# A change to a kernel

A Trainium2 kernel in raw Bass. Each change is traced through the code before it is run; then its result is given, and at the end why.

## The inputs

From the reference program:

~~~python
D_MODEL = 1024
BATCH = 1
SEQ = 512
DEPTH = 1
ATT_HEADS = 8
ATT_HEAD_DIM = 64
ATT_QK_WIDTH = ATT_HEADS * 2 * ATT_HEAD_DIM
ATT_V_WIDTH = ATT_HEADS * 2 * ATT_HEAD_DIM
ROPE_THETA = 10000.0
Q_BLOCK = 128
SSD_EXPAND = 2
SSD_INNER = SSD_EXPAND * D_MODEL
SSD_HEAD_DIM = 64
SSD_HEADS = SSD_INNER // SSD_HEAD_DIM
SSD_GROUPS = 8
SSD_HEADS_PER_GROUP = SSD_HEADS // SSD_GROUPS
SSD_STATE = 128
SSD_CONV = 4
SSD_CONV_CH = SSD_INNER + 2 * SSD_GROUPS * SSD_STATE
SSD_CHUNK = 128
IN_SPLITS = (ATT_QK_WIDTH, ATT_QK_WIDTH, ATT_V_WIDTH, SSD_INNER, SSD_CONV_CH, SSD_HEADS, D_MODEL, D_MODEL)
IN_COLS = sum(IN_SPLITS)
MOE_GROUPS = 8
MOE_EXPERTS_PER_GROUP = 8
MOE_EXPERTS = MOE_GROUPS * MOE_EXPERTS_PER_GROUP
MOE_TOP_K = 2
MOE_HIDDEN = 512
MOE_BLOCK = 128
NORM_EPS = 1e-6
SUBLN_EPS = 1e-5
SSD_NORM_EPS = 1e-5
HEAD_DIM = 64
N_MIX_HEADS = D_MODEL // HEAD_DIM
HEADS_PER_MIXER = N_MIX_HEADS // 4
GROUP_WIDTH = HEADS_PER_MIXER * HEAD_DIM
MOBA_BLOCK = 256
EPS = 1e-6
def setup_inputs(seed=0):
    out = dict(first_inputs(seed))
    for name, value in second_inputs(seed + 1).items():
        if name != "x":
            out[name + "_2"] = value
    return out
def setup_inputs(seed=0):
    import zlib
    import numpy as np
    out = dict(_drawn_inputs(seed))
    spreads = {}
    factors = {'ssd_norm_w': 3.169,
     'lambda_q1': 6.254,
     'subln_w': 3.484,
     'b_group_router': 4.834,
     'b_expert_router': 6.423,
     'attn_norm_g_2': 2.747,
     'moba_q_g_2': 8.0,
     'moba_k_g_2': 8.0,
     'mla_qlat_g_2': 8.0,
     'mla_kvlat_g_2': 5.728,
     'mla_q_g_2': 8.0,
     'mla_k_g_2': 8.0,
     'dil_q_g_2': 8.0,
     'dil_k_g_2': 8.0,
     'swa_q_g_2': 8.0,
     'swa_k_g_2': 8.0,
     'group_out_g_2': 3.645,
     'mlp_norm_g_2': 3.672}
    for name, (base, spread) in spreads.items():
        noise = np.random.default_rng([zlib.crc32(name.encode()), seed]).standard_normal(out[name].shape)
        drawn = base * np.exp(spread * noise) if base else spread * noise
        out[name] = jnp.asarray(drawn.astype(out[name].dtype))
    for name, factor in factors.items():
        out[name] = (out[name] * factor).astype(out[name].dtype)
    return out
~~~

## The kernel

This version passes the check below. Parts that the changes do not touch are left out, as marked.

~~~python
from contextlib import ExitStack
import numpy as np
import concourse.bass as bass
from concourse import mybir
F32 = mybir.dt.float32
F32R = mybir.dt.float32r
I32 = mybir.dt.int32
U32 = mybir.dt.uint32
ALU = mybir.AluOpType
ACT = mybir.ActivationFunctionType
AX = mybir.AxisListType
MUL, ADD, SUB, MAX, MIN = ALU.mult, ALU.add, ALU.subtract, ALU.max, ALU.min
EQ, GE, GT, LE = ALU.is_equal, ALU.is_ge, ALU.is_gt, ALU.is_le
S = 512
D = 1024
NT = 4
RING = 3
# ... lines 18 to 33 left out
    at, n = {}, 0
    for name, rows in VECS:
        at[name] = n
# ... lines 37 to 44 left out
    at, n = {}, 0
    for name, cols in CONSTS:
        at[name] = (n, n + cols)
        n += cols
    return at, n
def constants():
    at, n = const_cols()
# ... lines 52 to 74 left out
    for tt in range(4):
# ... lines 76 to 83 left out
    ang = np.arange(512, dtype=np.float32)[:, None] * inv2[None, :]
# ... lines 85 to 106 left out
class Arena:
    def __init__(self, start, end):
        self.at, self.end = (start + 63) // 64 * 64, end
    def take(self, shape):
        at = self.at
        self.at = at + (int(np.prod(shape[1:])) * 4 + 63) // 64 * 64
        assert self.at <= self.end, (shape, self.at, self.end)
        return at
def merged(na, nb):
    ia = ib = 0
    while ia < na or ib < nb:
        if ia < na and (ib >= nb or ia * nb <= ib * na):
            yield 0, ia
            ia += 1
        else:
            yield 1, ib
            ib += 1
def block_at(n):
    if n < 24:
        return n // 3, 512, n % 3 * 128
# ... lines 127 to 134 stand in the diff
            yield "w_expert_gate", e
            yield "w_expert_up", e
# ... lines 137 to 147 left out
SEG = ((0, 8), (1184, 8), (1952, 6))
ONCE = (
    ("once_v", ("vcol", "vcols", "lam", "wdl", "dts", "dtm", "da", "wrt", "rex", "rw", "AS", "nov", "rb", "inc",
              "idx", "ovn")),
    ("once_a", ("ssq", "lame", "dtr", "dte", "ecm", "rexd", "rwd")),
# ... lines 153 to 159 stand in the diff
    ("x5", "ya", 32), ("gT", "yd", 32), ("gh", "yn", 32), ("gl", "sq2", 32), ("gT3", "r2", 32), ("gm3", "si", 48),
    ("gh3", "tn", 40), ("gl3", "tc", 40), ("xT3", "raw", 24), ("mth", "rope", 16), ("mtl", "perm", 16), ("q4",
# ... lines 162 to 175 stand in the diff
def build(nc, t, out):
    v, a, g, pe, sp = nc.vector, nc.scalar, nc.gpsimd, nc.tensor, nc.sync
    s = {name: nc.alloc_semaphore("s_" + name) for name in SEMS}
    base = {}
# ... lines 180 to 184 left out
    def at(event, n):
        return s[event], base.get(event, 0) + n
    vs, as_, gs = Steps(v, s["dve"]), Steps(a, s["act"]), Steps(g, s["pool"])
    low, high = nc.sbuf_base, nc.sbuf_usable_end
    PM = Arena(low, high)
    def sb(name, shape, dt=F32, stack=PM):
        return nc.alloc_sbuf_tensor_at(name, shape, dt, offset=stack.take(shape))
    def sbs(name, n, shape, stack, dt=F32):
        return [sb(f"{name}{i}", shape, dt, stack) for i in range(n)]
    def over(name, shape, dt, offset):
        return nc.alloc_sbuf_tensor_at(name, shape, dt, offset=offset)
    persist = ExitStack()
    banks = [persist.enter_context(nc.psum_tensor(f"ps{i}", [128, 512], F32)) for i in range(8)]
# ... lines 198 to 203 left out
    region_a = PM.at
# ... lines 205 to 207 left out
    attT = sb("attT", [128, 8, S])
    hTl = over("hTl", [128, 8, S], F32R, region_a)
    hbs = [over(f"hb{i}", [128, 8, 128], F32R, region_a + 16384 + i * 4096) for i in range(4)]
    ring_at = PM.at
    ring = sbs("ring", RING, [128, 4096], PM)
    ringr = [over(f"ringr{i}", [128, 4096], F32R, ring_at + i * 16384) for i in range(RING)]
    rows_at, nrow = vec_rows()
    vcol = sb("vcol", [128, nrow + 128])
    sc = sb("sc", [128, 512])
    st = sb("st", [128, 256])
    ovn = sb("ovn", [128, 16], I32)
    work0 = PM.at
    WK = Arena(work0, high)
# ... lines 221 to 227 left out
    ang = sb("ang", [128, S], F32, small)
    rn = sb("rn", [128, S], F32, small)
    def col(name, i=0):
        return vcol[:, rows_at[name] + i:rows_at[name] + i + 1]
# ... lines 232 to 248 left out
    WT = Arena(WK.at, high)
    WS = Arena(work0, WK.at)
# ... lines 251 to 260 left out
    Rs = sbs("R", 2, [128, 4, 128], WS)
    Es = sbs("E", 2, [128, 4, 128], WS)
    cbs = sbs("cbm", 2, [128, 128], WS)
    xds = sbs("xd", 2, [128, 3, 256], WS)
# ... lines 265 to 284 stand in the diff
    h2v = h2d.rearrange("(n p) d -> p n d", p=128)
    RA = Arena(region_a, region_a + 65536)
    WR = Arena(work0 + 16384, work0 + 32768)
# ... lines 288 to 290 left out
    L = sb("L", [128, NT, 72], F32, WR)
# ... lines 292 to 353 left out
    H3h, H3l = (sb(f"H3{i}", [128, 8, S], F32R, WN) for i in "hl")
    rels = sbs("relu", 2, [128, S], WN) + [cc("causal")]
    RC = Arena(region_a + 16384, region_a + 65536)
    MTh, MTl = (sb(f"MT{i}", [128, 8, S], F32R, RC) for i in "hl")
    N3 = sb("N3", [128, NT, D], F32, RC)
    UA = Arena(region_a, region_a + 65536)
    UUh, UUl = (sb(f"UU{i}", [128, 16, S], F32R, UA) for i in "hl")
    def wview(name, c0, n):
        return t[name].rearrange("a (k p) n -> p (a k) n", p=128)[:, :, c0:c0 + n]
    def eview(name, e):
        return t[name][0, e].rearrange("(p k) n -> p (k n)", p=128)
    mix = []
    for h in range(8):
        mix.append((512, [(j * 128, 128, wview("w_in", j * 1024 + h * 128, 128)) for j in range(3)]))
    for gr in range(8):
        mix.append((512, [(0, 256, wview("w_in", 5120 + gr * 256, 256)), (256, 128, wview("w_in", 7168 + gr * 128, 128)),
# ... lines 370 to 381 stand in the diff
    late = []
    for cols in COLS_2:
        late.append((sum(x[2] for x in cols), [(o, n, wview("w_in_2", c0, n)) for o, c0, n in cols]))
    for half in range(2):
        late.append((512, [(0, 512, wview("w_o_2", half * 512, 512))]))
    for part in range(2):
        for c0 in range(part * 4, part * 4 + 4):
            late.append((512, [(0, 512, wview("w_up_2", c0 * 512, 512))]))
        for kk in range(part * 4, part * 4 + 4):
# ... lines 391 to 393 left out
    mix_in, moe_in, late_in = [], [], []
    for i, (width, pieces) in enumerate(mix):
# ... lines 396 to 400 left out
    for c in range(len(late)):
        count[slot_names[4 + c % 3]] += 16 * len(late[c][1])
        late_in.append((s[slot_names[4 + c % 3]], count[slot_names[4 + c % 3]]))
    def mix_used(i):
        if i < 8:
            return at("proj", 3 * i + 3)
# ... lines 407 to 415 stand in the diff
        name, e = moe_names[m]
        return at(MOE_USED[name], e + 1)
    def late_used(c):
        if c < 5:
            return at("p2", 4 * c + 4)
        if c < 7:
            return at("wo2", 4 * (c - 5) + 4)
        part, k = divmod(c - 7, 8)
# ... lines 424 to 429 stand in the diff
        sp.dma_start(X[:, :, :], t["x"].rearrange("a (n p) d -> p (a n) d", p=128)).then_inc(s["x"], 16)
        for name, n in VECS:
            r0 = rows_at[name]
            if n < 0:
                for half in range(2):
                    sp.dma_start(vrow[r0:r0 + 1, half * 64:half * 64 + 64], t[name]).then_inc(s["vecs"], 16)
# ... lines 436 to 439 left out
            else:
                sp.dma_start(vrow[r0:r0 + n, :], t[name].rearrange("a (r c) -> (a r) c", c=128)).then_inc(s["vecs"], 16)
        sp.dma_start(crow[:, :], t["conv_w"].rearrange("a k (r c) -> (a k r) c", c=128)).then_inc(s["vecs"], 16)
        for i, (width, pieces) in enumerate(mix):
            if i >= RING:
                sp.wait_ge(*mix_used(i - RING))
            for c0, n, src in pieces:
# ... lines 447 to 461 stand in the diff
                sp.wait_ge(*at("lg", 4))
                sp.wait_ge(*at("h2d", 128))
            sp_moe(m)
    def sp_moe(m):
        sp.dma_start(slots[m % 9][:, :], moe[m]).then_inc(s[slot_names[m % 9]], 16)
    def sp_late(c):
        width, pieces = late[c]
        for c0, n, src in pieces:
# ... lines 470 to 478 left out
    def sp_overflow():
        ob = slots[0]
        used = None
        for name, e in moe_order(NOV):
# ... lines 483 to 485 left out
            src = t[name].rearrange("a e (p k) n -> p (a e) (k n)", p=128)[:, bass.ds(er, 1), :]
# ... lines 487 to 489 left out
        for tt in range(NT):
# ... lines 491 to 504 left out
    held = {}
    def bank(i):
        if i in held:
            pe.wait_ge(*held.pop(i))
        return banks[i]
# ... lines 510 to 513 left out
    def mm3(o, lhs, rhs, ks_, start=True, stop=True):
        for n, k in enumerate(ks_):
            (lh, ll), (rh, rl) = lhs(k), rhs(k)
            pe.matmul(o, lh, rh, start=start and n == 0, stop=False)
            pe.matmul(o, lh, rl, start=False, stop=False)
            m = pe.matmul(o, ll, rh, start=False, stop=stop and n == len(ks_) - 1)
        return m
# ... lines 521 to 526 left out
        held[7] = at("vcol", 1)
# ... lines 528 to 535 left out
        pe.wait_ge(*at("htl", 8))
    def pe_proj(n, part):
# ... lines 538 to 546 stand in the diff
            if n < 24:
                held[n % 2] = at("raw", n + 1)
            elif n < 72:
# ... lines 550 to 556 stand in the diff
        pe.matmul(b[:, :], cc("perm"), raws[j][:, :], start=True, stop=True).then_inc(s["perm"], 1)
        held[2] = at("rope", 2 * h + j + 1)
    def pe_values_turned(h):
        b = bank(2)
        pe.wait_ge(*at("raw", 3 * h + 3))
        pe_turn4(b, lambda k: raws[2][:, k * 128:k * 128 + 128]).then_inc(s["vT"], 1)
        held[2] = at("vv", h + 1)
# ... lines 564 to 566 left out
        if step in (4, 6):
# ... lines 568 to 628 left out
    def pe_group_turned(gr, i):
        src = (accs[0], accs[1], BTs[gr % 2], accs[0], accs[1])[i]
# ... lines 631 to 633 left out
        held[2] = at("tc", 5 * gr + i + 1)
    def pe_group(gr, step):
        j, half = divmod(step, 2)
        if step < 12:
            pe_proj(24 + 6 * gr + j, half)
        if half and j in (1, 2, 3, 5):
# ... lines 640 to 642 left out
    def pe_scan(gr, n):
        c = n - 3
        if 0 <= c < 4:
            q = 4 * gr + c
            ck = slice(c * 128, c * 128 + 128)
            b = bank(5)
            if c > 0:
                pe.wait_ge(*at("st", 3 * gr + c))
                pe.matmul(b[:, 256:512], CTs[gr % 2][:, ck], stas[(3 * gr + c - 1) % 3][:, :], start=True, stop=True)
            pe.wait_ge(*at("em", q + 1))
            pe.wait_ge(*at("xd", q + 1))
            for r in range(4):
                m = pe.matmul(b[:, r * 64:r * 64 + 64], Es[q % 2][:, r, :], xds[q % 2][:, 0, r * 64:r * 64 + 64],
                              start=True, stop=True)
            m.then_inc(s["yd"], 1)
            held[5] = at("ya", q + 1)
            if c < 3:
                b = bank(6)
                if c == 0:
                    pe.wait_ge(*at("tc", 5 * gr + 3))
                pe.matmul(b[:, 0:256], Bks[gr % 2][:, c, :], xds[q % 2][:, 1, :], start=True,
                          stop=True).then_inc(s["sp"], 1)
                held[6] = at("st", 3 * gr + c + 1)
        c = n - 1
        if 0 <= c < 4:
            q = 4 * gr + c
            ck = slice(c * 128, c * 128 + 128)
            b = bank(3)
            if c == 0:
                pe.wait_ge(*at("si", 6 * gr + 4))
            pe.matmul(b[:, 0:128], BTs[gr % 2][:, ck], CTs[gr % 2][:, ck], start=True, stop=True).then_inc(s["cb"], 1)
            held[3] = at("cbm", q + 1)
            b = bank(4)
            pe.wait_ge(*at("R", q + 1))
            pe.matmul(b[:, :], cc("gt"), Rs[q % 2][:, :, :].rearrange("p a b -> p (a b)"), start=True,
                      stop=True).then_inc(s["sg"], 1)
            held[4] = at("E", q + 1)
        if n == 8:
            for j in range(2):
                b = bank(7 - j)
# ... lines 683 to 727 stand in the diff
            if i == 0:
                pe.wait_ge(*at("x2", 2 * tt + 2))
            pe_turn4(b, lambda k: X2[:, tt, (i * 4 + k) * 128:(i * 4 + k) * 128 + 128]).then_inc(s["h2T"], 1)
            held[4 + i] = at("h2V", tt + 1) if i == 0 else at("h2A", tt + 1)
    def pe_logits(tt):
# ... lines 733 to 737 left out
        for k in range(8):
            m = pe.matmul(b[:, 0:72], H2T[:, k, tt * 128:tt * 128 + 128], wrt[:, k, :],
                          start=k == 0, stop=k == 7)
# ... lines 741 to 747 stand in the diff
                if tt == 0:
                    pe.wait_ge(*mix_in[34 + half])
# ... lines 750 to 755 stand in the diff
                if tt > 0 and half == 0:
# ... lines 757 to 765 left out
        for tt in range(NT):
            m = pe.matmul(b[0:64, 0:1], AS[:, tt, :], cc("ones")[:, 0:1], start=tt == 0, stop=tt == NT - 1)
        m.then_inc(s["cnt"], 1)
        held[3] = at("nov", 1)
        b = bank(0)
        pe.matmul(b[:, 0:256], cc("lt"), asf, start=True, stop=False)
        for tt in range(NT - 1):
# ... lines 773 to 776 left out
        held[0] = at("rb", 1)
# ... lines 778 to 781 left out
        held[2] = at("inc", 1)
# ... lines 783 to 786 left out
        held[1] = at("idx", 1)
    def pe_first():
        pe_start()
        for step in range(7):
            pe_head(0, step)
        for side, n in merged(49, 28):
# ... lines 793 to 796 left out
        for side, n in merged(16, 9):
# ... lines 798 to 803 left out
        for gr in range(7):
            for side, n in merged(13, 9):
                if side == 0:
# ... lines 807 to 814 stand in the diff
    def pe_experts(e0, e1, landed):
# ... lines 816 to 820 left out
        def up(e):
            pe.wait_ge(*at("e_xc", e + 1))
            for j in range(2):
                b = bank(2 + 2 * j + e % 2)
                w3, semaphore, value = landed(("w_expert_gate", "w_expert_up")[j], e)
# ... lines 826 to 834 left out
        def down(e):
# ... lines 836 to 843 left out
            w3, semaphore, value = landed("w_expert_down", e)
# ... lines 845 to 880 left out
        held[b_i] = at("t4V", i // 2 + 1) if i % 2 == 0 else at("t4A", i // 2 + 1)
# ... lines 882 to 970 left out
        tt, part = divmod(k, 4)
# ... lines 972 to 993 left out
    def pe_mlp():
        for part in range(2):
# ... lines 996 to 1007 left out
            for c in range(4):
                rec = 6 + 8 * part + c
                hi, lo = cols3(whs[rec % 2], 4, 1024), cols3(ringr[(1, 2, 0)[(5 + rec) % 3]], 4, 1024)
# ... lines 1011 to 1024 left out
    def pe_second():
        held.clear()
        for tt in range(NT):
# ... lines 1028 to 1048 left out
        for half in range(2):
            hi, lo = cols3(whs[half], 8, 512), cols3(ringr[(1, 2, 0)[(5 + half) % 3]], 8, 512)
            for tt in range(NT + half):
# ... lines 1052 to 1062 left out
                    held[4 + tt] = at("x4", 4 * half + tt + 1)
                if half and tt:
# ... lines 1065 to 1075 stand in the diff
        for tt in range(NT):
            m = a.activation(XN[:, tt, :], X[:, tt, :], ACT.Square, scale=1.0 / 32, accum_out=st[:, 8 + tt:9 + tt])
        m.then_inc(s["ssq"], 1)
        a.wait_ge(*at("vcols", 1))
        for k in range(8):
            a.wait_ge(*at("xT", k + 1))
            a.activation(hTh[:, k, :], banks[k][:, :], ACT.Copy, scale=col("norm_mix_w", k)).then_inc(s["hth"], 1)
# ... lines 1083 to 1096 left out
        if step in (0, 2, 4):
# ... lines 1098 to 1100 left out
        if step in (1, 3, 5):
# ... lines 1102 to 1146 left out
    def act_group_turned(gr, i):
# ... lines 1148 to 1150 left out
        if gr >= 2 and i == 0:
            a.wait_ge(*at("xd", 4 * gr - 4))
        if gr >= 2 and i == 2:
            a.wait_ge(*at("sp", 3 * gr - 3))
        if gr >= 2 and i == 3:
            a.wait_ge(*at("yz", 4 * gr - 4))
        a.copy(dst, banks[2][:, :].rearrange("p (a b) -> p a b", a=NT)).then_inc(s["tc"], 1)
# ... lines 1158 to 1164 stand in the diff
            a.wait_ge(*at("proj", n + 1))
            if m >= 2:
                a.wait_ge(*at("cv", m - 1))
            a.copy(us[m % 2][:, 4:516], banks[n % 2][:, :]).then_inc(s["u"], 1)
            acc = (accs[0], accs[1], BTs[gr % 2], CTs[gr % 2])[j]
            a.wait_ge(*at("cv", m + 1))
            a.activation(acc[:, :], acc[:, :], ACT.Silu).then_inc(s["si"], 1)
# ... lines 1172 to 1175 left out
        if half and j in (1, 2, 3, 5):
# ... lines 1177 to 1179 left out
    def act_scan(gr, n):
        if 0 <= n - 3 < 4:
            q = 4 * gr + n - 3
            a.wait_ge(*at("yz", q + 1))
            a.activation(yys[q % 2][:, 1, :], yys[q % 2][:, 0, :], ACT.Square, scale=1.0 / 16,
                         accum_out=st2s[q % 4][:, 0:1]).then_inc(s["sq2"], 1)
        if 0 <= n - 1 < 4:
            q = 4 * gr + n - 1
            a.wait_ge(*at("sg", q + 1))
            if q >= 2:
# ... lines 1190 to 1216 stand in the diff
                a.wait_ge(*at("h2T", 2 * tt))
                a.copy(H2T[:, 4:8, (tt - 1) * 128:tt * 128],
                       banks[5][:, :].rearrange("p (k c) -> p k c", k=4)).then_inc(s["h2A"], 1)
            if tt < NT:
                a.wait_ge(*at("x2", 2 * tt + 2))
                a.activation(H2[:, tt, :], X2[:, tt, :], ACT.Square, scale=1.0 / 32,
                             accum_out=st[:, 32 + tt:33 + tt]).then_inc(s["q3"], 1)
# ... lines 1224 to 1229 left out
    def act_first():
        act_start()
        for step in range(7):
            act_head(0, step)
        for side, n in merged(49, 28):
# ... lines 1235 to 1238 left out
        for side, n in merged(16, 9):
# ... lines 1240 to 1245 left out
        for gr in range(7):
            for side, n in merged(13, 9):
                if side == 0:
# ... lines 1249 to 1256 stand in the diff
    def act_experts(e0, e1):
        for e in range(e0, e1 + 1):
# ... lines 1259 to 1268 left out
    def act_hi2(b):
# ... lines 1270 to 1278 left out
        cs = slice(q * 2 * n, q * 2 * n + 2 * n)
        a.copy(h2bs[b % 4][:, 0:2 * n], ring[(1, 2, 0)[c % 3]][:, cs]).then_inc(s["hi2"], 1)
    def act_combine():
        for tt in range(NT):
# ... lines 1283 to 1285 left out
        for tt in range(NT):
# ... lines 1287 to 1367 left out
        for tt in range(NT):
# ... lines 1369 to 1372 left out
        tt, part = divmod(k, 4)
# ... lines 1374 to 1385 left out
    def act_wh(rec, q):
# ... lines 1387 to 1392 left out
        cs = slice(q * 1024, q * 1024 + 1024)
# ... lines 1394 to 1402 left out
        for half in range(2):
# ... lines 1404 to 1434 left out
    def act_second():
        act_combine()
        for c in range(5):
            act_project(c)
        attention_2(act_attention_2, act_mla)
# ... lines 1440 to 1450 stand in the diff
        v.tensor_copy(vcol[:, :], banks[7][:, 0:nrow + 128]).then_inc(s["vcol"], 1)
        v.wait_ge(*at("vcol", 1))
        v.tensor_scalar(col("subln_w"), col("subln_w"), 0.8, None, MUL)
# ... lines 1454 to 1459 left out
        for tt in range(NT):
# ... lines 1461 to 1484 left out
            v.tensor_scalar(dst[:, :], dst[:, :], -3.1415925, None, MAX).then_inc(s["ang"], 1)
# ... lines 1486 to 1496 left out
        v.tensor_tensor(dst[:, :], dst[:, :], raws[j][:, :], ADD).then_inc(s["rope"], 1)
    def dve_head(h, step):
        if step in (4, 6):
            dve_rope(h, step // 2 - 2)
        if step in (0, 2, 4):
# ... lines 1502 to 1563 left out
        j, half = divmod(step, 2)
# ... lines 1565 to 1576 left out
            v.scalar_tensor_tensor(acc, u[:, 1:513], conv_col(0, ch), acc, MUL, ADD).then_inc(s["cv"], 1)
    def dve_scan(gr, n):
# ... lines 1579 to 1584 left out
        if 0 <= c < 4:
            q, k = 4 * gr + c, 3 * gr + c
            y, xd, b = yys[q % 2], xds[q % 2], banks[5]
# ... lines 1588 to 1607 left out
            v.tensor_tensor(y[:, 0, :], y[:, 0, :], zss[gr % 2][:, c, :], MUL).then_inc(s["yz"], 1)
# ... lines 1609 to 1630 left out
        if 0 <= c < 4:
            q = 4 * gr + c
            v.wait_ge(*at("r2", q + 1))
            if gr >= 2 and c == 0:
# ... lines 1635 to 1666 stand in the diff
        v.wait_ge(*at("r3", tt + 1))
        v.scalar_tensor_tensor(L[:, tt, :], banks[6 + tt % 2][:, 0:72], st[:, 36 + tt:37 + tt], sc[:, o:o + 72], MUL,
                               ADD).then_inc(s["L"], 1)
    def dve_h2(tt):
        v.wait_ge(*at("r3", tt + 1))
# ... lines 1672 to 1684 left out
        for tt in range(NT + 1):
# ... lines 1686 to 1739 left out
        rank, eid, ovs, over_, hi, pos, blk = (s2k[:, i, :] for i in range(7))
# ... lines 1741 to 1788 left out
    def dve_first():
        dve_start()
        for step in range(7):
            dve_head(0, step)
        for side, n in merged(49, 28):
# ... lines 1794 to 1797 left out
        for side, n in merged(16, 9):
# ... lines 1799 to 1804 left out
        for gr in range(7):
            for side, n in merged(13, 9):
                if side == 0:
# ... lines 1808 to 1815 stand in the diff
    def dve_experts(e0, e1):
# ... lines 1817 to 1837 left out
    def dve_lo2(b):
        c, q = divmod(b, 4)
        n = late[c][0]
        cs = slice(q * 2 * n, q * 2 * n + 2 * n)
# ... lines 1842 to 1844 left out
    def dve_norm_turned(dsth, dstl, bufs, i0, tt, names, weights):
        done, out_, high_, low_ = names
        for i in range(2):
            u = bufs[(i0 + i) % len(bufs)]
            c0 = rows_at[weights] + i * 4
# ... lines 1850 to 1855 left out
        for i in range(2):
            u = bufs[(i0 + i) % len(bufs)]
            ks_, ts = slice(i * 4, i * 4 + 4), slice(tt * 128, tt * 128 + 128)
# ... lines 1859 to 1865 left out
        for tt in range(NT):
# ... lines 1867 to 1883 left out
        c0, n = SEG[si]
        o = si * 8
        sq = A1[:, 3, :]
        for tt in tiles:
# ... lines 1888 to 1892 left out
        c0, n = SEG[si]
# ... lines 1894 to 2002 left out
        for tt in range(NT):
# ... lines 2004 to 2007 left out
        tt, part = divmod(k, 4)
# ... lines 2009 to 2035 left out
            v.tensor_tensor(x2, u1, u3, ADD).then_inc(s["rp"], 1)
# ... lines 2037 to 2043 left out
        cs, i = slice(q * 1024, q * 1024 + 1024), (1, 2, 0)[(5 + rec) % 3]
# ... lines 2045 to 2057 left out
        for half in range(2):
# ... lines 2059 to 2107 left out
    def pool_scan(gr, n):
# ... lines 2109 to 2119 left out
        if 0 <= c < 4:
            q = 4 * gr + c
            xd, x = xds[q % 2], xss[gr % 2]
# ... lines 2123 to 2130 left out
            g.tensor_tensor(v4(xd[:, 1, :]), v4(xd[:, 0, :]), bc(etail[:, c, hs]), MUL).then_inc(s["xd"], 1)
    def pool_first():
# ... lines 2133 to 2135 left out
        g.dma_start(wdt[:, :, :], wview("w_in", 9216, 32)).then_inc(s["wdt"], 16)
        g.wait_ge(*at("consts", 16))
        g.wait_ge(*at("ssq", 1))
        pool_rstd(st[:, 12:16], st[:, 8:12], 1e-6, "rs1")
        for n in range(37):
            pool_attention(n)
# ... lines 2142 to 2161 stand in the diff
                pool_rstd(st[:, 36 + tt:37 + tt], st[:, 32 + tt:33 + tt], 1e-6, "r3")
            if tt > 0:
                g.wait_ge(*at("h2", tt))
                for k in range(2):
                    g.dma_start(h2v[:, k * NT + tt - 1, :], H2[:, tt - 1, :]).then_inc(s["h2d"], 16)
        g.dma_start(wuq[:, :, :], wview("mla_w_uq_2", 0, 384)).then_inc(s["mla"], 16)
# ... lines 2168 to 2201 left out
        g.tensor_tensor(rs2[:, :, c0:c1], ss2[:, :, c0:c1], mh2[:, :, c0:c1], ALU.pow).then_inc(s["rsr"], 1)
# ... lines 2203 to 2213 left out
        tt, part = divmod(k, 4)
# ... lines 2215 to 2225 left out
            g.tensor_tensor(st[:, 88 + n:89 + n], st[:, 68 + n:69 + n], st[:, 76 + n:77 + n], MUL).then_inc(s["r45"], 1)
# ... lines 2227 to 2288 left out
~~~

## The check

Each version is built for the chip and then run in the instruction-level simulator with its race detector on. The run must end, and the outputs must be finite and agree with the reference within bounds. A version can fail by a data race, a semaphore race, a deadlock, NaN or inf, wrong values, a read of memory that it has not written, or a refusal by the build. The simulator fills memory that was never written with NaN and refuses most reads of bytes that still belong to an earlier tile. The race detector takes semaphore waits and drains, with what follows from them, as order. Queue order serves between TensorE's matmuls and transposes, except in the row-tile case below; on another engine it does not order a compute instruction's write after an earlier compute instruction's read, whatever the distance. It also counts as data races, when nothing orders them, two engines on one PSUM bank and 32-partition quadrant, reads included; two matmuls from different row tiles of one tiling mode into one bank and quadrant; and two Pool instructions in which different Q7 cores both read or both write the same 16 partitions, the cores being counted from each operand's start partition. A wait on an engine's compute instruction covers its earlier compute instructions. Most reads of SBUF or PSUM bytes last written under another tensor's name are refused, padding included.

## Change 1, to the kernel above

~~~diff
--- before.py
+++ after.py
@@ -127,8 +127,9 @@
     if n < 72:
         gr, j = divmod(n - 24, 6)
         return (8 + 2 * gr, 512, j * 128) if j < 4 else (9 + 2 * gr, 256, (j - 4) * 128)
-    half, k = divmod(n - 72, 8)
-    return 24 + 5 * half + k // 4 * 2, 512, k % 4 * 128
+    if n < 96:
+        return 6 + n // 4, 512, n % 4 * 128
+    return 6 + n // 4, 1024, n % 4 * 256
 def moe_order(count):
     for e in range(count + 1):
         if e < count:
@@ -153,7 +154,7 @@
     ("once_pe", ("vt", "dtp", "dtt", "cum", "cnt", "rk", "blks")),
 )
 AFTER = (
-    ("hi2", "hi", 88), ("lo2", "lo", 88), ("pq", "proj", 88), ("p2", "sc", 64), ("sc2", "smax", 64), ("smax2",
+    ("hi2", "hi", 112), ("lo2", "lo", 112), ("pq", "proj", 112), ("p2", "sc", 64), ("sc2", "smax", 64), ("smax2",
     "mx", 32), ("mx2", "ex", 32), ("e2", "w", 32), ("sT2", "wT", 32), ("wt2A", "wt", 32), ("pv2", "val", 32),
     ("mix", "sqv", 32), ("rc2", "rv", 32), ("wh", "at", 32), ("wl", "u", 32), ("um2", "cv", 32), ("re", "R", 32),
     ("sq3", "cb", 32), ("uh", "cbm", 32), ("ul", "sg", 32), ("dn", "E", 32), ("dq", "em", 32), ("x4b", "xd", 32),
@@ -162,14 +163,14 @@
     "vT", 8), ("q5", "vv", 8), ("r4", "hT", 8), ("r5", "attV", 4), ("cm", "attA", 4),
 )
 SEMS = (
-    "E", "L", "R", "act", "am", "ang", "ap", "at", "attA", "attV", "bcast", "bi0", "bi1", "bp", "cb", "cbm",
+    "E", "L", "R", "act", "am", "ang", "at", "ath", "atl", "attA", "attV", "bcast", "bi0", "bi1", "cb", "cbm",
     "consts", "cv", "cy0", "cy1", "cy2", "cy3", "dve", "e_dm", "e_gm", "e_hT", "e_hc", "e_hd", "e_sg", "e_um",
     "e_xT", "e_xc", "e_yc", "em", "ex", "fn", "gq", "grs", "gs", "gss", "gx0", "gx1", "gx2", "h2", "h2A", "h2T",
     "h2V", "h2d", "hT", "hi", "hth", "htl", "lg", "lo", "ls", "m1", "mk", "mla", "mm", "mq", "mr", "ms", "mt",
     "mx", "n0", "n1", "n2", "nl", "oB", "ob", "once_a", "once_pe", "once_v", "out", "p2A", "p2V", "perm", "pool",
-    "proj", "q3", "q6", "qkT", "qmA", "qmV", "quart0", "quart1", "quart2", "r2", "r3", "r45", "raw", "ring0",
-    "ring1", "ring2", "ringx0", "ringx1", "ringx2", "ringx3", "ringy0", "ringy1", "rope", "rot", "rp", "rs1",
-    "rsr", "rt", "rv", "sc", "sg", "si", "sig", "smax", "snk", "soA", "soV", "sp", "spill", "sq2", "sqd", "sqv",
+    "proj", "q3", "q6", "qkT", "qmA", "qmV", "quart0", "quart1", "quart2", "quart3", "r2", "r3", "r45", "raw",
+    "ring0", "ring1", "ring2", "ringx0", "ringx1", "ringx2", "ringx3", "ringy0", "ringy1", "rope", "rot", "rp",
+    "rs1", "rsr", "rt", "rv", "sc", "sg", "si", "sig", "smax", "snk", "soA", "soV", "sp", "spill", "sq2", "sqv",
     "ssr", "st", "t4", "t4A", "t4V", "tab", "tc", "tn", "u", "vT", "val", "vecs", "vv", "w", "wT", "wdt", "wo",
     "wo2", "wt", "wt2V", "x", "x2", "x2in", "x3", "x4", "xT", "xd", "xn", "y0", "y1", "yT", "ya", "yd", "yn", "yz",
 )
@@ -265,20 +266,19 @@
     yys = sbs("yy", 2, [128, 2, 256], WS)
     yns = sbs("yn", 2, [128, NT, 256], WS)
     stas = sbs("sta", 3, [128, 256], WS)
-    so = sb("so", [128, 2, S], F32, WS)
+    soh, sol = sb("soh", [128, 2, S], F32R, WS), sb("sol", [128, 2, S], F32R, WT)
     st2s = sbs("st2", 4, [128, 4], WS)
-    ssdd = nc.dram_tensor("ssdd", (2048, S), F32, kind="Internal").ap()
+    ssdd = [nc.dram_tensor(f"ssd{i}", (2048, S), F32R, kind="Internal").ap() for i in "hl"]
     WM = Arena(work0, high)
     X2 = sb("X2", [128, NT, D], F32, WM)
     mT = sb("mT", [128, 8, S], F32, WM)
-    WH = Arena(WM.at, high - 16384)
-    sga = sb("sga", [128, 4, S], F32, WM)
-    m2s = sbs("m2", 2, [128, S], WM)
-    sqs = sbs("sq", 3, [128, 4, S], WM)
-    assert WM.at <= high - 16384
-    H2 = sb("H2", [128, NT, D], F32, WH)
-    H2T = sb("H2T", [128, 8, S], F32, WH)
-    WX = Arena(high - 16384, high)
+    sga = over("sga", [128, 8, S], F32, work0 + 57344)
+    sqs = [over(f"sq{i}", [128, 2, 2, S], F32R, work0 + (32768, 40960, 49152, 73728)[i]) for i in range(4)]
+    attTh = over("attTh", [128, 8, S], F32R, work0 + 32768)
+    attTl = over("attTl", [128, 8, S], F32R, region_a + 49152)
+    H2 = over("H2", [128, NT, D], F32, work0 + 57344)
+    H2T = over("H2T", [128, 8, S], F32, work0 + 32768)
+    WX = Arena(work0 + 49152, work0 + 57344)
     wrt = sb("wrt", [128, 8, 72], F32, WX)
     frow = sb("frow", [128, D], F32, WX)
     h2d = nc.dram_tensor("h2d", (2 * S, D), F32, kind="Internal").ap()
@@ -370,12 +370,12 @@
                           (384, 128, wview("w_in", 8192 + gr * 128, 128))]))
         mix.append((256, [(0, 256, wview("w_in", 3072 + gr * 256, 256))]))
     for half in range(2):
-        o = half * 512
-        mix.append((512, [(0, 512, wview("w_in", 9248 + o, 512))]))
-        mix.append((512, [(0, 512, wview("w_branch_attn", o, 512))]))
-        mix.append((512, [(0, 512, wview("w_in", 10272 + o, 512))]))
-        for kk in range(2):
-            mix.append((512, [(0, 512, wview("w_branch_ssd", o, 512)[:, kk * 8:kk * 8 + 8, :])]))
+        mix.append((512, [(0, 512, wview("w_in", 9248 + half * 512, 512))]))
+        mix.append((512, [(0, 512, wview("w_branch_attn", half * 512, 512))]))
+    for half in range(2):
+        mix.append((512, [(0, 512, wview("w_in", 10272 + half * 512, 512))]))
+    for q in range(4):
+        mix.append((1024, [(0, 1024, wview("w_branch_ssd", 0, 1024)[:, q * 4:q * 4 + 4, :])]))
     for half in range(2):
         mix.append((512, [(0, 512, wview("w_out", half * 512, 512))]))
     moe = [eview(name, e) for name, e in moe_order(64)]
@@ -407,9 +407,7 @@
         if i < 24:
             return at("proj", 24 + (i - 8) // 2 * 6 + (4, 6)[i % 2])
         if i < 34:
-            half, k = divmod(i - 24, 5)
-            return (at("proj", 76 + 8 * half), at("ap", 4 * half + 4), at("proj", 80 + 8 * half),
-                    at("sqd", 3 * half + 2), at("bp", 4 * half + 4))[k]
+            return at("proj", 72 + 4 * (i - 24) + 4)
         return at("wo", 7 + i - 34)
     moe_names, overflow_names = list(moe_order(64)), list(moe_order(NOV))
     def moe_used(m):
@@ -424,6 +422,15 @@
         if k < 4:
             return at("um2", 16 * part + 4 * k + 4)
         return at("dq", 3 * part + k - 3) if k < 7 else at("dn", 8 * part + 8)
+    def block_of(buf, n):
+        i, width, c0 = block_at(n)
+        if n < 96:
+            return cols3(buf, 8, width)[:, :, c0:c0 + 128]
+        return cols3(buf, 4, width)[:, :, c0:c0 + 256]
+    def high_of(n):
+        if n < 96:
+            return hbs[n % 4][:, :, :]
+        return hbs[n % 4][:, :, :].rearrange("p k c -> p (k c)").rearrange("p (k c) -> p k c", k=4)
     def cols3(buf, k, n):
         return buf[:, 0:k * n].rearrange("p (k n) -> p k n", k=k)
     def sp_first():
@@ -447,15 +454,16 @@
                 dst = cols3(ring[i % RING], src.shape[1], width)[:, :, c0:c0 + n]
                 sp.dma_start(dst, src).then_inc(s[f"ring{i % RING}"], 16)
             for gr in range(8):
-                if i == min(14 + 2 * gr, 26):
-                    sp.wait_ge(*at("soV", gr + 1))
-                    sp.wait_ge(*at("soA", gr + 1))
-                    sp.dma_start(ssdd[gr * 256:gr * 256 + 256, :].rearrange("(j p) s -> p j s", p=128),
-                                 so[:, :, :]).then_inc(s["spill"], 16)
+                if i == min(14 + 2 * gr, 27):
+                    sp.wait_ge(*at("soV", 2 * gr + 2))
+                    for dram, half in zip(ssdd, (soh, sol)):
+                        sp.dma_start(dram[gr * 256:gr * 256 + 256, :].rearrange("(j p) s -> p j s", p=128),
+                                     half[:, :, :]).then_inc(s["spill"], 16)
         for m in range(9):
             if m == 0:
-                sp.wait_ge(*at("proj", 88))
-                sp.wait_ge(*at("ap", 8))
+                sp.wait_ge(*at("proj", 96))
+            if m == 1:
+                sp.wait_ge(*at("proj", 112))
             if 4 <= m < 7:
                 sp.wait_ge(*mix_used((34, 35, 33)[m - 4]))
             if m == 7:
@@ -538,9 +546,8 @@
         if part == 0:
             bank(n % 2)
             pe.wait_ge(*at("lo", n + 1))
-        i, width, c0 = block_at(n)
-        lo = cols3(ringr[i % RING], 8, width)
-        m = mm3(banks[n % 2][:, :], lambda k: (hbs[n % 4][:, k, :], lo[:, k, c0:c0 + 128]),
+        lo = block_of(ringr[block_at(n)[0] % RING], n)
+        m = mm3(banks[n % 2][:, :], lambda k: (hbs[n % 4][:, k, :], lo[:, k, :]),
                 lambda k: (hTh[:, k, :], hTl[:, k, :]), range(part * 4, part * 4 + 4), part == 0, part == 1)
         if part:
             m.then_inc(s["proj"], 1)
@@ -550,7 +557,7 @@
                 gr, j = divmod(n - 24, 6)
                 held[n % 2] = at("u", 4 * gr + j + 1) if j < 4 else at("si", 6 * gr + j + 1)
             else:
-                held[n % 2] = at("sig", n - 71)
+                held[n % 2] = at("sig", (n - 71, n - 75, n - 79)[(n - 72) // 8])
     def pe_perm(h, j):
         b = bank(2)
         pe.wait_ge(*at("raw", 3 * h + j + 1))
@@ -683,45 +690,41 @@
                 if j == 0:
                     pe.wait_ge(*at("yn", 4 * gr + 4))
                 pe_turn4(b, lambda k: yns[gr % 2][:, k, j * 128:j * 128 + 128]).then_inc(s["yT"], 1)
-                held[7 - j] = at("soV", gr + 1) if j == 0 else at("soA", gr + 1)
+                held[7 - j] = at("soV", 2 * gr + j + 1)
+    def pe_attention_out(n):
+        f = n - 76 if n < 80 else n - 80
+        b = bank(2 + f % 2)
+        pe.wait_ge(*at("lo", n + 1))
+        if f == 0:
+            pe.wait_ge(*at("atl", 2))
+        lo = block_of(ringr[block_at(n)[0] % RING], n)
+        mm3(b[:, :], lambda k: (hbs[n % 4][:, k, :], lo[:, k, :]), lambda k: (attTh[:, k, :], attTl[:, k, :]),
+            range(8)).then_inc(s["proj"], 1)
+        held[2 + f % 2] = at("am", f + 1)
+    def pe_ssd_out(n):
+        q, b = divmod(n - 96, 4)
+        hi, lo = high_of(n), block_of(ringr[block_at(n)[0] % RING], n)
+        pe.wait_ge(*at("lo", n + 1))
+        for e in (2 * q, 2 * q + 1):
+            pe.wait_ge(*at(f"quart{e % 4}", e // 4 * 32 + 32))
+        for f in (2 * b, 2 * b + 1):
+            cs = slice(f % 2 * 128, f % 2 * 128 + 128)
+            if q == 0:
+                bank(f)
+            m = mm3(banks[f][:, :], lambda k: (hi[:, k, cs], lo[:, k, cs]),
+                    lambda k: tuple(sqs[(2 * q + k // 2) % 4][:, i, k % 2, :] for i in range(2)), range(4), q == 0, q == 3)
+            if q == 3:
+                held[f] = at("m1", f + 1)
+        m.then_inc(s["proj"], 1)
     def pe_branches():
-        for half in range(2):
-            base = 72 + 8 * half
-            for j in range(4):
-                pe_proj(base + j, 0)
-                pe_proj(base + j, 1)
-            if half == 0:
-                pe.wait_ge(*at("attV", 4))
-                pe.wait_ge(*at("attA", 4))
-            pe.wait_ge(*mix_in[25 + 5 * half])
-            w3 = cols3(ring[(25 + 5 * half) % RING], 8, 512)
-            for j in range(4):
-                b = bank(2 + j % 2)
-                for k in range(8):
-                    m = pe.matmul(b[:, :], w3[:, k, j * 128:j * 128 + 128], attT[:, k, :], start=k == 0, stop=k == 7)
-                m.then_inc(s["ap"], 1)
-                held[2 + j % 2] = at("am", 4 * half + j + 1)
-            for j in range(4, 8):
-                pe_proj(base + j, 0)
-                pe_proj(base + j, 1)
-            for q in range(4):
-                if q % 2 == 0:
-                    i = 27 + 5 * half + q // 2
-                    pe.wait_ge(*mix_in[i])
-                    w3 = cols3(ring[i % RING], 8, 512)
-                quarter = 4 * half + q
-                pe.wait_ge(*at(f"quart{quarter % 3}", quarter // 3 * 16 + 16))
-                for j in range(4):
-                    if q == 0:
-                        bank(4 + j)
-                    for k in range(4):
-                        m = pe.matmul(banks[4 + j][:, :], w3[:, q % 2 * 4 + k, j * 128:j * 128 + 128],
-                                      sqs[quarter % 3][:, k, :], start=q == 0 and k == 0, stop=q == 3 and k == 3)
-                    if q == 3:
-                        m.then_inc(s["bp"], 1)
-                        held[4 + j] = at("m1", 4 * half + j + 1)
-                if q < 3:
-                    m.then_inc(s["sqd"], 1)
+        for n in range(76, 112):
+            if n >= 96:
+                pe_ssd_out(n)
+            elif n < 88 and n % 8 >= 4:
+                pe_attention_out(n)
+            else:
+                pe_proj(n, 0)
+                pe_proj(n, 1)
     def pe_out_turned(tt):
         for i in range(2):
             b = bank(4 + i)
@@ -741,7 +744,6 @@
         m.then_inc(s["lg"], 1)
         held[6 + tt % 2] = at("L", tt + 1)
     def pe_out():
-        pe.wait_ge(*at("mt", 8))
         for tt in range(NT):
             for half in range(2):
                 w3 = cols3(ring[(34 + half) % RING], 8, 512)
@@ -750,6 +752,8 @@
                 i = 2 * (tt % 2) + half
                 b = bank(i)
                 for k in range(8):
+                    if tt == 0 and half == 0:
+                        pe.wait_ge(*at("mt", k + 1))
                     m = pe.matmul(b[:, :], mT[:, k, tt * 128:tt * 128 + 128], w3[:, k, :], start=k == 0, stop=k == 7)
                 m.then_inc(s["wo"], 1)
                 held[i] = at("x2", 2 * tt + half + 1)
@@ -807,8 +811,11 @@
                     pe_group(gr + 1, n)
                 else:
                     pe_scan(gr, n)
-        for n in range(9):
-            pe_scan(7, n)
+        for side, n in merged(8, 9):
+            if side == 0:
+                pe_proj(72 + n // 2, n % 2)
+            else:
+                pe_scan(7, n)
         pe_branches()
         pe_out()
         pe_router()
@@ -1065,11 +1072,11 @@
                     pe_mlp_turned(tt - 1)
         pe_mlp()
     def act_hi(n):
-        i, width, c0 = block_at(n)
+        i = block_at(n)[0]
         a.wait_ge(*mix_in[i])
         if n >= 4:
             a.wait_ge(*at("proj", n - 3))
-        a.copy(hbs[n % 4][:, :, :], cols3(ring[i % RING], 8, width)[:, :, c0:c0 + 128]).then_inc(s["hi"], 1)
+        a.copy(high_of(n), block_of(ring[i % RING], n)).then_inc(s["hi"], 1)
     def act_start():
         a.dma_start(C[:, :], t["consts"]).then_inc(s["consts"], 16)
         a.wait_ge(*at("x", 16))
@@ -1158,7 +1165,7 @@
     def act_group(gr, step):
         j, half = divmod(step, 2)
         n = 24 + 6 * gr + j
-        if step < 12 and half == 0 and n + 3 < 80:
+        if step < 12 and half == 0:
             act_hi(n + 3)
         if half and j < 4:
             m = 4 * gr + j
@@ -1190,27 +1197,41 @@
                 a.wait_ge(*at("yd", q - 1))
             a.activation(Es[q % 2][:, :, :].rearrange("p a b -> p (a b)"), banks[4][:, :], ACT.Exp).then_inc(s["E"], 1)
         if n == 8:
-            a.wait_ge(*at("yT", 2 * gr + 2))
             if gr:
-                a.wait_ge(*at("spill", 16 * gr))
-            a.activation(so[:, 1, :], banks[6][:, :], ACT.Copy, scale=col("ssd_norm_w", gr * 2 + 1)).then_inc(s["soA"], 1)
+                a.wait_ge(*at("spill", 32 * gr))
+            for j in range(2):
+                a.wait_ge(*at("yT", 2 * gr + j + 1))
+                a.activation(soh[:, j, :], banks[7 - j][:, :], ACT.Copy,
+                             scale=col("ssd_norm_w", gr * 2 + j)).then_inc(s["soA"], 1)
+    def act_gate(n, m):
+        a.wait_ge(*at("proj", n + 1))
+        if m == 0:
+            a.wait_ge(*at("tn", 40))
+            a.wait_ge(*at("cv", 32))
+            a.wait_ge(*at("yz", 28))
+            a.wait_ge(*at("xd", 28))
+        if m >= 8:
+            a.wait_ge(*at("am", m - 7))
+        a.activation(sga[:, m % 8, :], banks[n % 2][:, :], ACT.Sigmoid).then_inc(s["sig"], 1)
+    def act_first_gates(step):
+        n = 72 + step // 2
+        if step % 2 == 0:
+            act_hi(n + 3)
+        else:
+            act_gate(n, n - 72)
     def act_branches():
-        for half in range(2):
-            for k in range(8):
-                n = 72 + 8 * half + k
-                if n + 3 < 80 or 80 <= n < 85:
-                    act_hi(n + 3)
-                a.wait_ge(*at("proj", n + 1))
-                if k >= 4:
-                    a.wait_ge(*at("am", 4 * half + k - 3))
-                elif half:
-                    a.wait_ge(*at("m1", k + 1))
-                elif k == 0:
-                    a.wait_ge(*at("soV", 8))
-                a.activation(sga[:, k % 4, :], banks[n % 2][:, :], ACT.Sigmoid).then_inc(s["sig"], 1)
-            if half == 0:
-                for n in range(80, 83):
-                    act_hi(n)
+        for n in range(76, 112):
+            if n + 3 < 112:
+                act_hi(n + 3)
+            if n == 76:
+                a.wait_ge(*at("attV", 4))
+                for i in range(2):
+                    ks_ = slice(i * 4, i * 4 + 4)
+                    a.copy(attTh[:, ks_, :], attT[:, ks_, :]).then_inc(s["ath"], 1)
+            if 80 <= n < 84:
+                act_gate(n, n - 76)
+            if 88 <= n < 96:
+                act_gate(n, n - 80)
     def act_out():
         for tt in range(NT + 1):
             if tt > 0:
@@ -1249,8 +1270,11 @@
                     act_group(gr + 1, n)
                 else:
                     act_scan(gr, n)
-        for n in range(9):
-            act_scan(7, n)
+        for side, n in merged(8, 9):
+            if side == 0:
+                act_first_gates(n)
+            else:
+                act_scan(7, n)
         act_branches()
         act_out()
         act_router()
@@ -1440,11 +1464,9 @@
         act_mix_out()
         act_mlp()
     def dve_lo(n):
-        i, width, c0 = block_at(n)
-        cs = slice(c0, c0 + 128)
+        i = block_at(n)[0]
         v.wait_ge(*at("hi", n + 1))
-        v.tensor_tensor(cols3(ringr[i % RING], 8, width)[:, :, cs], cols3(ring[i % RING], 8, width)[:, :, cs],
-                        hbs[n % 4][:, :, :], SUB).then_inc(s["lo"], 1)
+        v.tensor_tensor(block_of(ringr[i % RING], n), block_of(ring[i % RING], n), high_of(n), SUB).then_inc(s["lo"], 1)
     def dve_start():
         v.wait_ge(*at("consts", 16))
         v.wait_ge(*at("vt", 1))
@@ -1635,32 +1657,35 @@
                 v.wait_ge(*at("yT", 2 * gr - 2))
             v.tensor_scalar(yns[gr % 2][:, c, :], yys[q % 2][:, 0, :], st2s[q % 4][:, 1:2], None, MUL).then_inc(s["yn"], 1)
         if n == 8:
-            v.wait_ge(*at("yT", 2 * gr + 1))
-            if gr:
-                v.wait_ge(*at("spill", 16 * gr))
-            v.tensor_scalar(so[:, 0, :], banks[7][:, :], col("ssd_norm_w", gr * 2), None, MUL).then_inc(s["soV"], 1)
+            for j in range(2):
+                v.wait_ge(*at("soA", 2 * gr + j + 1))
+                v.scalar_tensor_tensor(sol[:, j, :], banks[7 - j][:, :], col("ssd_norm_w", gr * 2 + j), soh[:, j, :], MUL,
+                                       SUB).then_inc(s["soV"], 1)
+    def dve_first_gates(step):
+        if step % 2 == 0:
+            dve_lo(74 + step // 2)
     def dve_branches():
-        for half in range(2):
-            base = 72 + 8 * half
-            for k in range(4):
-                dve_lo(base + k + 2)
-            if half == 0:
-                v.wait_ge(*at("spill", 128))
-            for j in range(4):
-                f = 4 * half + j
-                v.wait_ge(*at("ap", f + 1))
-                v.wait_ge(*at("sig", 8 * half + j + 1))
-                v.tensor_tensor(mT[:, f, :], banks[2 + j % 2][:, :], sga[:, j, :], MUL).then_inc(s["am"], 1)
-            for k in range(4, 8):
-                if base + k + 2 < 88:
-                    dve_lo(base + k + 2)
-            for j in range(4):
-                f = 4 * half + j
-                v.wait_ge(*at("bp", f + 1))
-                v.wait_ge(*at("sig", 8 * half + j + 5))
-                v.tensor_tensor(m2s[f % 2][:, :], banks[4 + j][:, :], sga[:, j, :], MUL).then_inc(s["m1"], 1)
-                v.wait_ge(*at("m1", f + 1))
-                v.tensor_tensor(mT[:, f, :], mT[:, f, :], m2s[f % 2][:, :], ADD).then_inc(s["mt"], 1)
+        for n in range(76, 112):
+            if n + 2 < 112:
+                dve_lo(n + 2)
+            if n == 76:
+                for i in range(2):
+                    ks_ = slice(i * 4, i * 4 + 4)
+                    v.wait_ge(*at("ath", i + 1))
+                    v.tensor_tensor(attTl[:, ks_, :], attT[:, ks_, :], attTh[:, ks_, :], SUB).then_inc(s["atl"], 1)
+                v.wait_ge(*at("spill", 256))
+            if n < 88 and n % 8 >= 4:
+                f = n - 76 if n < 80 else n - 80
+                v.wait_ge(*at("proj", n + 1))
+                v.wait_ge(*at("sig", f + 1))
+                v.tensor_tensor(mT[:, f, :], banks[2 + f % 2][:, :], sga[:, f, :], MUL).then_inc(s["am"], 1)
+            if n >= 108:
+                for f in (2 * (n - 108), 2 * (n - 108) + 1):
+                    v.wait_ge(*at("proj", n + 1))
+                    v.wait_ge(*at("sig", f + 9))
+                    v.tensor_tensor(sga[:, f, :], banks[f][:, :], sga[:, f, :], MUL).then_inc(s["m1"], 1)
+                    v.wait_ge(*at("m1", f + 1))
+                    v.tensor_tensor(mT[:, f, :], mT[:, f, :], sga[:, f, :], ADD).then_inc(s["mt"], 1)
     def dve_logits(tt):
         o = sc_at["b_group_router"][0]
         v.wait_ge(*at("lg", tt + 1))
@@ -1808,8 +1833,11 @@
                     dve_group(gr + 1, n)
                 else:
                     dve_scan(gr, n)
-        for n in range(9):
-            dve_scan(7, n)
+        for side, n in merged(8, 9):
+            if side == 0:
+                dve_first_gates(n)
+            else:
+                dve_scan(7, n)
         dve_branches()
         dve_out()
         dve_router()
@@ -2142,20 +2170,20 @@
         for gr in range(8):
             for n in range(9):
                 pool_scan(gr, n)
-        g.wait_ge(*at("spill", 128))
+        g.wait_ge(*at("spill", 256))
         g.dma_start(X2[:, :, :], t["x"].rearrange("a (n p) d -> p (a n) d", p=128)).then_inc(s["x2in"], 16)
+        for e in range(8):
+            if e == 0:
+                g.wait_ge(*at("proj", 88))
+            if e >= 4:
+                g.wait_ge(*at("proj", 96 + (e - 4) // 2 * 4 + 4))
+            for i in range(2):
+                g.dma_start(sqs[e % 4][:, i, :, :], ssdd[i][e * 256:e * 256 + 256, :].rearrange(
+                    "(j p) s -> p j s", p=128)).then_inc(s[f"quart{e % 4}"], 16)
+        g.wait_ge(*at("proj", 112))
         g.dma_start(wrt[:, :, 0:8], wview("w_group_router", 0, 8)).then_inc(s["rt"], 16)
         g.dma_start(wrt[:, :, 8:72], wview("w_expert_router", 0, 64)).then_inc(s["rt"], 16)
         g.dma_start(frow[:, :], t["norm_ffn_w"].to_broadcast([128, D])).then_inc(s["rt"], 16)
-        for quarter in range(8):
-            if quarter >= 3:
-                half, q = divmod(quarter - 3, 4)
-                if q < 3:
-                    g.wait_ge(*at("sqd", 3 * half + q + 1))
-                else:
-                    g.wait_ge(*at("bp", 4 * half + 4))
-            src = ssdd[quarter % 4 * 512:quarter % 4 * 512 + 512, :].rearrange("(j p) s -> p j s", p=128)
-            g.dma_start(sqs[quarter % 3][:, :, :], src).then_inc(s[f"quart{quarter % 3}"], 16)
         for tt in range(NT + 1):
             if tt < NT:
                 g.wait_ge(*at("q3", tt + 1))
~~~

### Trace

1. Hunks in order.
 - `block_at`: n up to 111, and n >= 96 gets width 1024.
 - `AFTER`: bases 88 -> 112. `SEMS`: `ath`, `atl`, `quart3` in; `ap`, `bp`, `sqd` out.
 - Buffers: `soh` (WS), `sol` (WT) and the DRAM pair `ssdd`, all F32R. `sga`, four `sqs`, `attTh`, `attTl`, `H2`, `H2T` and `WX` at fixed offsets.
 - `mix`: entries 24..33 reordered. `mix_used`, `block_of`, `high_of` follow.
 - `sp_first`: two spill DMAs per group, new moe waits.
 - PE: `pe_proj`, `pe_attention_out`, `pe_ssd_out` (banks 0..7), `pe_out`, merged tail.
 - ACT: `act_hi`, `soh`, gates, `attTh`. DVE: `dve_lo`, `sol`, `attTl`, `am`/`m1`/`mt`. Pool: `sqs` loads.

2. Block indices. n=72 gives 24, n=76 gives 25, n=95 gives 29, n=96 gives 30, n=111 gives 33. The `mix` order is gate, attn, gate, attn, gate, gate, four ssd quarters, two `w_out`. `mix_used(24)` is proj 76 and `mix_used(33)` is proj 112, the last n of each block plus one. Each of n=72..111 increments `proj` once, so base 112 agrees.

3. Hi/lo pipeline. `act_group` reaches hi(74), first gates give 75..78, branches 79..111. `dve_first_gates` gives lo 74..77 and branches 78..111. hi(n) waits proj n-3, which matches four `hbs`. At n=96, `high_of` views 1024 elements as 4 x 256. No gap.

4. PE banks. `held[n % 2]` uses sig n-71 for 72..75 (1..4), n-75 for 80..83 (5..8), n-79 for 88..95 (9..16). ACT gates use m = 0..3, 4..7, 8..15, the same counts. Attention f=0..7 alternates banks 2 and 3, held by `am`. The ssd sums open banks 0..7 only at q=0, after `bank(f)`, one group per bank, closing at q=3. `pe_out` takes banks 0..3 after m1 1..4.

5. Could the loader deadlock? At i=27, SP waits proj 76, which PE reaches inside the merged tail, using blocks 24 only. hi(78) needs block 25, loaded earlier. The gr=6 spill goes after block 26. `act_scan(7, 8)` needs spill 224 = 7 x 32, then SP needs soV 16, then DVE needs spill 256. Block 27 is issued before the last spill. Closed: no cycle.

6. Quarter buffers. e=0..3 load after proj 88. e=4,5 wait proj 100, when q=0 has used slots 0 and 1; e=6,7 wait proj 104. Each e adds 32, and PE waits `e // 4 * 32 + 32`. `sqs[0]`, `sqs[1]` span 32768..49152 and reuse `attTh`, whose last reader is n=87, proj 88. `wrt` and `frow` (6400 bytes at 49152) wait proj 112. `H2` over `sga` follows x2, hence wo and mt 8.

7. Gate reuse: m=8..15 waits am 1..8 before overwriting `sga`. DVE forms `sga` in place, waits m1, adds into `mT`. `pe_out` waits mt k+1 for each k on its first use. Closed.

8. `soh`/`sol`: ACT waits yT then writes `soh`, DVE waits soA then reads the same bank and writes `sol`. SP waits soV 2*gr+2, which covers soA transitively. The ACT wait on spill 32*gr protects the old `soh`, and DVE inherits it through soA. Banks 7 and 6 are never read by both engines at once.

9. Are the operands of the spill legal? Before, it was `sp.dma_start(ssdd[...], so[:, :, :])` with both sides F32. Now `ssdd` is `nc.dram_tensor(f"ssd{i}", (2048, S), F32R, ...)`, and `soh`, `sol` are F32R. The call is still `sp.dma_start(dram[...], half[:, :, :])`, issued from SP, thus a hardware-generated DMA. The Trainium skill's page "DMA: Bandwidth & Descriptors" says that a float32r source is read as float32, so a transfer with a float32r destination always counts as a cast, that casting in a DMA is only for GpSimd, and that this split is enforced at build time. The spill's destination is float32r, so equal names on both sides do not rescue it. Every group 0..7 issues two such transfers, with no condition.

10. Does another printed DMA show the contrary? The ring loads on SP write `ring`, which is F32; `ringr` is only an overlay written by DVE. The x and vector loads have no F32R destination either. The Pool loads into `sqs` are F32R to F32R, but they go from GpSimd, where a cast is allowed. Nothing printed is an F32R destination from SP or ACT. The finding stands.

11. `attTh` (work0+32768..49152) is written by ACT at n=76 after proj 76 and attV 4, and neither orders the last spill DMA or the DVE read of `soh`. Does `soh` share those bytes? The printed WS buffers put it at least 30720 bytes past WS's start plus the omitted lines; those lines decide whether it overlaps. This is a possible race, not a proven one. `sga` m=0..3 during scan 7 likewise depends on the omitted WT order; its waits tn 40, cv 32, yz 28, xd 28 look chosen for it.

12. `attTl` sits at region_a+49152. The allocation at 205-207 is omitted, but the moe waits fit it: slot 0 after proj 96, slot 1 after proj 112. In-place subtraction on DVE is elementwise, and `attT` has no later reader in the printed lines.

13. Weighing: counts, banks and quarter slots close. The float32r spill from SP is met while the kernel is built, before any schedule matters, and is unconditional; the `attTh`/`soh` race is only possible and would come later. The forecast is a refusal by the build.

Verdict before the run: the build refuses it (chance of passing: 17 in 100).

### Result

The version was refused by the build.

~~~text
ValueError: only gpsimd can initiate dmas that cast (dtypes that differ, or float32r to float32r), but attempted to cast in_=AP(tensor=SBTensorHandle(name='soh_144', shape=VecI64([128, 2, 512]), dtype=dt.float32r, base_partition=0, manual_sbuf_range=(187520, 191616), manual_base_name='soh', donated_from=None), offset=0, ap=[[1024, 128], [512, 2], [1, 512]], const_val=None, runtime_checks=(), dep_tracking_offset=None) to out=AP(tensor=DRamTensorHandle(name='ssdh', shape=VecI64([2048, 512]), dtype=dt.float32r, base_partition=0, manual_sbuf_range=None, manual_base_name=None, donated_from=None), offset=0, ap=[[512, 128], [65536, 2], [1, 512]], const_val=None, runtime_checks=(), dep_tracking_offset=None)
  line 2314, in kernel: build(nc, t, out)
  line 2270, in build: sp_first()
  line 460, in sp_first: sp.dma_start(dram[gr * 256:gr * 256 + 256, :].rearrange("(j p) s -> p j s", p=128),
~~~

## Trying a fix

Step 9 found this fault. The message ties it to line 460 in `sp_first`: `soh_144` [128, 2, 512] goes to `ssdh`, both float32r, which only gpsimd may initiate. The `sol` pair shares that call. A repair can issue both spills from Pool after each group's `soV`, keeping the float32r split.

~~~diff
--- before.py
+++ after.py
@@ -454,10 +454,4 @@
                 dst = cols3(ring[i % RING], src.shape[1], width)[:, :, c0:c0 + n]
                 sp.dma_start(dst, src).then_inc(s[f"ring{i % RING}"], 16)
-            for gr in range(8):
-                if i == min(14 + 2 * gr, 27):
-                    sp.wait_ge(*at("soV", 2 * gr + 2))
-                    for dram, half in zip(ssdd, (soh, sol)):
-                        sp.dma_start(dram[gr * 256:gr * 256 + 256, :].rearrange("(j p) s -> p j s", p=128),
-                                     half[:, :, :]).then_inc(s["spill"], 16)
         for m in range(9):
             if m == 0:
@@ -2171,4 +2165,8 @@
             for n in range(9):
                 pool_scan(gr, n)
+            g.wait_ge(*at("soV", 2 * gr + 2))
+            for dram, half in zip(ssdd, (soh, sol)):
+                g.dma_start(dram[gr * 256:gr * 256 + 256, :].rearrange("(j p) s -> p j s", p=128),
+                            half[:, :, :]).then_inc(s["spill"], 16)
         g.wait_ge(*at("spill", 256))
         g.dma_start(X2[:, :, :], t["x"].rearrange("a (n p) d -> p (a n) d", p=128)).then_inc(s["x2in"], 16)
~~~

Both float32r transfers now leave from gpsimd, so the refusal goes. The total stays 32 per group and 256 in all. Pool now stops after `pool_scan(gr, 8)` until `soV` reaches 2 * gr + 2; that needs only work of group `gr`, and the printed group steps need nothing of Pool's next group, so no cycle appears. The main risk is a fault in the fixed-offset overlays, whose layouts are partly left out. Chance of passing: 75 in 100.

The patched version failed with a data race.

~~~text
RaceCondition: Single-core race (core 0)
WRITE(attTh_157) without proper synchronization with prior op WRITE(soh_144) which is Activation instruction #468, but this WRITE is only synchronized with Activation instructions through #465.
Prior Instruction I-6136 : ACT Activation wait:S[s_yT]>=15 out=[dt.float32r@soh_144_set:[[1024, 128], [1, 512]]] in=[dt.float32@ps7_set:[[512, 128], [1, 512]], 0, dt.float32@vcol_65_set+54:[[234, 128], [1, 1]], 0] func=ActivationFunctionType.Copy  update:S[s_soA]++1
Current Instruction I-6144 : ACT TensorCopy out=[dt.float32r@attTh_157_set+2048:[[4096, 128], [1, 2048]]] in=[dt.float32@attT_53_set+2048:[[4096, 128], [1, 2048]]]  update:S[s_ath]++1
~~~

### A second try, on top of the first

The first fault is gone: the build accepts the Pool spills, and the overlap that step 11 left open now shows. The message's prior write, after yT 15, is group 7's `soh[:, 0, :]`, `manual_sbuf_range` (187520, 191616). The current write is the second `attTh` copy at n == 76, elements from 2048 on, so work0 + 40960 to 49152, bytes shared with `soh`. The change's `attTh` overlay brings this about: ACT waits `mix_in[25]`, `proj` 76 and `attV` 4, and none of them follows instruction #468. The DVE subtraction and the last spill DMA also read `soh` unordered. A repair can put the copies after all three. Waiting for `spill` 256 does: it follows `soV` 16, hence `soA` 16, `yT` 16 and Pool's group 7 scan. DVE and Pool have that wait already; ACT lacks it.

~~~diff
--- before.py
+++ after.py
@@ -1219,4 +1219,5 @@
                 act_hi(n + 3)
             if n == 76:
+                a.wait_ge(*at("spill", 256))
                 a.wait_ge(*at("attV", 4))
                 for i in range(2):
~~~

ACT now writes `attTh` only after the last spill has read `soh` and after the group 7 work that feeds it. Pool issues that spill after its scan and `soV` 16, which need nothing from ACT past its own scan, so no cycle arises. `attTl` follows through `ath`. The remaining risk is a later overlay, such as the `sqs` or `H2T` regions, or a value error; their printed waits look complete. Chance of passing: 80 in 100.

The patched version passed the check.

The run confirms both repairs for the check; the patched version was not run on a chip. The patch cures both faults. Spilling from Pool gives up SP's issue of the spills and holds Pool after each group until `soV`; the new ACT wait gives up any overlap of the `attTh` copies with the last spill. DVE's own `spill` 256 wait now follows from `ath` 2. The message does not show that the first copy overlaps `soh`. The first try says that the wait for `soV` needs only work of group `gr`. In queue order it also follows steps 0 to 11 of group `gr + 1`, or for group 7 the eight gate steps, since `merged` puts these before scan step 8. Part of those steps and of `pool_scan` is left out, so that no cycle arises rests on the run.

## Why change 1 failed

The deciding rule is in the message: only gpsimd may initiate a DMA that casts, and float32r to float32r counts as one. The Trainium skill's page "DMA: Bandwidth & Descriptors" gives the reason: a float32r source is read as float32, so a float32r destination always casts, and the build enforces the split. Before the change `so` and `ssdd` were both `F32`, so the SP queue copied without a cast.

The second fault is independent of the first. Buffers placed by offset on shared bytes need an order, by semaphore waits or drains and what follows from them, from the last uses of the old one by other instructions to the first write of the new one, where a compute instruction makes that write. Queue order on ACT does not supply it, even though ACT also made the earlier write, and the DVE and DMA reads need it too. Before the change no `attTh` existed: TensorE read `attT` directly, and nothing copied it over bytes that the scan still used.

On a chip. The build refuses this version, so no program exists and nothing reaches a chip.

The trace in hindsight. The forecast was right. Step 9 decided it: SP issues the spill, its destination is float32r, and equal dtypes do not help.

Step 11 named the second fault, and the run after the first try bore it out: `attTh` and `soh` do share bytes. It named the DVE read and the spill DMA as unordered; the pair reported was ACT's own earlier write, which it did not name. Its 30720 bytes recount correctly, and it was right to leave the placement to the omitted lines. Step 13 ranked that race as only possible; it was real, and the build stopped before it could show.

Step 12 goes further than the printed lines in "In-place subtraction": the line writes `attTl` from `attT` and `attTh`, and whether `attTl` lies on the bytes of `attT` depends on the lines that place `attT`, which are left out. Its fit with the moe waits is a guess.

Step 10 goes further than the printed lines on the x and vector loads: the declarations of `X`, `vrow` and `crow` are left out. It also does not treat `sp_moe`, whose destination `slots` is declared in left-out lines. That the build accepts the patched version shows that none of these SP loads is a cast.

The patched version passed with the printed counts of steps 2 to 4, 6 and 7 unchanged. In step 5 the spills no longer stand in SP's queue, so its order of block 27 and the last spill no longer applies.

To carry over. When a change turns a buffer and its DRAM spill into float32r, check which engine issues each DMA with a float32r destination: from SP or ACT it is a refused cast even when the source is float32r too. Then check that the first write of each buffer placed by offset is ordered after the last uses of the bytes under it, earlier writes of the same engine included.
